# A change to a kernel

A Trainium2 kernel in raw Bass. Each change is traced through the code before it is run; then its result is given, and at the end why.

## The inputs

From the reference program:

~~~python
D_MODEL = 1024
BATCH = 1
SEQ = 256
DEPTH = 1
CHUNK = 64
N_META = 16
SB_BLOCK = 128
HEAD_DIM = 64
SB_HEADS = D_MODEL // 128
RW_HEADS = D_MODEL // 128
C_SB = SB_HEADS * HEAD_DIM
C_RW = RW_HEADS * HEAD_DIM
W_LORA = 64
A_LORA = 64
V_LORA = 32
G_LORA = 160
RW_COLS = 3 * C_RW + W_LORA + A_LORA + G_LORA
IN_COLS = 3 * C_SB + RW_COLS + 2 * D_MODEL
FFN_HIDDEN = ((8 * D_MODEL // 3 + 255) // 256) * 256
RMS_EPS = 1e-6
GN_EPS = 64e-5
DEPTH_2 = 2
N_MIX_HEADS = D_MODEL // HEAD_DIM
A_Q_HEADS = N_MIX_HEADS // 2
A_KV_HEADS = 2
B_Q_HEADS = N_MIX_HEADS - A_Q_HEADS
B_KV_HEADS = 2
MIX_WIDTH = (A_Q_HEADS + B_Q_HEADS) * HEAD_DIM
QA_W = A_Q_HEADS * HEAD_DIM
KVA_W = A_KV_HEADS * HEAD_DIM
QB_W = B_Q_HEADS * HEAD_DIM
KVB_W = B_KV_HEADS * HEAD_DIM
IN_WIDTH = QA_W + 2 * KVA_W + QB_W + 2 * KVB_W
SPLITS = [QA_W, QA_W + KVA_W, QA_W + 2 * KVA_W, QA_W + 2 * KVA_W + QB_W,
          QA_W + 2 * KVA_W + QB_W + KVB_W]
BLOCK = 128
WINDOW = 128
GRID_W = 64
def setup_inputs(seed=0):
    out = dict(first_inputs(seed))
    for name, value in second_inputs(seed + 1).items():
        if name != "x":
            out[name + "_2"] = value
    return out
def setup_inputs(seed=0):
    import zlib
    import numpy as np
    out = dict(_drawn_inputs(seed))
    spreads = {}
    factors = {'w_up': 3.917,
     'a0': 4.467,
     'k_k': 3.899,
     'k_a': 2.988,
     'ln_x_w': 3.396,
     'ln_x_b': 3.059,
     'qn_g_2': 8.0,
     'kn_g_2': 8.0,
     'sink_2': 8.0,
     'gn_a_g_2': 6.753,
     'gn_b_g_2': 7.287,
     'peer_u_2': 2.932}
    for name, (base, spread) in spreads.items():
        noise = np.random.default_rng([zlib.crc32(name.encode()), seed]).standard_normal(out[name].shape)
        drawn = base * np.exp(spread * noise) if base else spread * noise
        out[name] = __import__('jax').numpy.asarray(drawn.astype(out[name].dtype))
    for name, factor in factors.items():
        out[name] = (out[name] * factor).astype(out[name].dtype)
    return out
~~~

## The kernel

This version passes the check below. Parts that the changes do not touch are left out, as marked.

~~~python
from contextlib import ExitStack
import numpy as np
import concourse.bass as bass
from concourse import mybir
F32 = mybir.dt.float32
U32 = mybir.dt.uint32
F32R = mybir.dt.float32r
BF = mybir.dt.bfloat16
ALU = mybir.AluOpType
ACT = mybir.ActivationFunctionType
AXX = mybir.AxisListType.X
NT = 272
NQ = 256
RAW = 3
PARTS = 6
AHEAD = 2
UN = 1024
HU = 512
# ... lines 19 to 21 left out
CONST = {}
_o = 0
for _n, _w in (("ident", 128), ("cos", 128), ("sin", 128), ("negd", 512), ("iota", 128), ("tri", 128), ("ones", 128),
               ("bones", 128), ("zneg", 416), ("strict", 128), ("incl", 128), ("lv1", 128),
               ("lvT", 7 * 128), ("scan", NT)):
    CONST[_n] = (_o, _w)
    _o += _w
NCONST = _o
KEPT = CONST["tri"][0]
WORK = CONST["scan"][0] - KEPT
# ... lines 32 to 39 left out
def constants():
    c = np.zeros((128, NCONST), np.float32)
    def put(n, a):
        o, w = CONST[n]
# ... lines 44 to 61 left out
    put("lv1", lv[0].T)
# ... lines 63 to 67 left out
    co, si = np.cos(ang), np.sin(ang)
    cc = np.stack([co, co], 2).reshape(2, 128, 64).transpose(1, 0, 2)
    ss = np.stack([-si, si], 2).reshape(2, 128, 64).transpose(1, 0, 2)
    put("cos", cc)
# ... lines 72 to 74 left out
    put("negd", nd.reshape(2, 128, 256).transpose(1, 0, 2))
    put("iota", np.broadcast_to(f, (128, 128)))
    return c
class Signals:
    def __init__(self):
        self.sem, self.n, self.at = {}, {}, {}
        self.make = None
    def up(self, key, *steps, by=1):
        if self.make and key not in self.sem:
            self.sem[key] = self.make(key)
        self.n[key] = self.n.get(key, 0) + by
        for x in steps:
            assert self.make or x not in self.at, x
            assert not self.make or self.at[x] == (key, self.n[key]), x
            self.at[x] = (key, self.n[key])
        return self.sem.get(key), by
    def to(self, *step):
        assert not self.make or step in self.at, step
        return self.at.get(step, ("", 0))
    def now(self, key):
        return key, self.n[key]
class Waits:
    def __init__(self, e, s):
        self.e, self.s, self.past = e, s, {}
    def wait_ge(self, key, n):
        if self.s.make and n > self.past.get(key, 0):
            self.past[key] = n
            if key not in self.s.sem:
                self.s.sem[key] = self.s.make(key)
            self.e.wait_ge(self.s.sem[key], n)
# ... lines 105 to 107 left out
def stream(d):
    out = []
    both, pool, dve = ("dve", "pool"), ("pool", "pool"), ("dve", "dve")
    def add(name, src, cut=True, dims=None, low=both):
        out.append((name, src, cut, dims, low))
# ... lines 113 to 130 left out
    for l in range(2):
        for i in range(3):
            for g in range(4):
                src = d["w_in_2"][l, g * 256:(g + 1) * 256, i * 512:(i + 1) * 512]
                add(("win", l, i, g), src.rearrange("(k p) n -> p k n", p=128), dims=2,
# ... lines 136 to 145 left out
class Units:
    def __init__(self, m):
        self.m, self.i, self.cut_to = m, 0, 0
# ... lines 149 to 154 left out
        n = min(n, len(self.m.units))
        out = self.m.units[self.cut_to:n]
        self.cut_to = max(self.cut_to, n)
        return [u for u in out if u.cut]
class Unit:
    def __init__(self, m, i, name, src, cut, dims, low, g):
        self.i, self.name, self.src, self.cut = i, name, src, cut
        o = (i % RAW) * UN
        self.raw = m.raw[:, o:o + UN]
        self.slot = self.raw.rearrange("p (k n) -> p k n", k=dims) if dims else self.raw
        self.slot_key = f"raw{i % RAW}"
        self.g = (g, g + 1)
        self.low = low
        o = (g % PARTS) * HU
        self.hi2, self.lo2 = m.hi[:, o:o + UN], m.lo[:, o:o + UN]
        self.hi, self.lo, self.half = [], [], []
        for k in range(2):
            o = ((g + k) % PARTS) * HU
            self.hi.append(m.hi[:, o:o + HU])
            self.lo.append(m.lo[:, o:o + HU])
            self.half.append(self.raw[:, k * HU:(k + 1) * HU])
    def part(self, k):
        return self.hi[k], self.lo[k]
    def chunk(self, c):
# ... lines 179 to 186 stand in the diff
        self.units = []
        g = 0
        for i, (name, src, cut, dims, low) in enumerate(stream(d)):
            self.units.append(Unit(self, i, name, src, cut, dims, low, g))
            g += 2 if cut else 0
        ar = self.ar
        self.Hv = H[:, :].rearrange("p (t n) -> p t n", t=2)
        self.out = out.rearrange("b (t p) n -> p (b t) n", p=128)
        self.meta = ar(16192, 1024)[0:16, :]
        self.lora, self.gup, self.gup2 = ar(29000, 512), ar(29512, 512), ar(30024, 512)[0:32, :]
        self.nfin, self.bc, self.bc1 = ar(4096, 1024), ar(22000, 2048), ar(26624, 2048)
        self.XT = [T[n][:, :].rearrange("p (c t) -> p c t", c=8) for n in ("HTh", "HTl")]
        self.HT = [T[n][:, 0:2048].rearrange("p (c t) -> p c t", c=8) for n in ("HTh", "HTl")]
        self.scr = ar(0, 1024)
        self.xs = ar(1024, 3072).rearrange("p (i n) -> p i n", i=3)
        self.tok = ((self.meta, 16), (self.Hv[:, 0, :], 128), (self.Hv[:, 1, :], 128))
        self.one = self.C("ident").bitcast(BF)
        v4 = self.v4
        self.RW = ar(16192, 15 * NT).rearrange("p (i t) -> p i t", i=15)
        self.PBF = ar(20272, 4 * 273).rearrange("p (i t) -> p i t", i=4)
        self.DT = ar(30536, NT)
        self.TMP = [ar(21364 + i * T1, T1) for i in range(7)]
        self.SW, self.AA, self.KK, self.RN, self.CUM, self.KM, self.RK = (v4(t) for t in self.TMP)
        self.ATf, self.BTf, self.KTf, self.RTf = (ar(i * T1, T1) for i in range(4))
# ... lines 211 to 232 left out
        self.AC = [[T[n][:, i * 256:(i + 1) * 256] for n in ("WH", "WL")] for i in range(2)]
# ... lines 234 to 255 left out
        self.KS = ar(8192, 2048).rearrange("p (a n) -> p a n", a=16)
        at = [16384]
        def take(n, dt=F32):
            v = ar(at[0], n)
            at[0] += n
            return v if dt is F32 else v.bitcast(dt)
        self.V16 = take(512).rearrange("p (t a s) -> p t a s", t=2, a=16)
        self.IUf = take(512, U32)
        self.IU = self.IUf.rearrange("p (t a s) -> p t a s", t=2, a=16)
        self.I16f = take(512)
        self.TSf = take(256)
        self.TS = self.TSf.rearrange("p (t h s) -> p t h s", t=2, h=8)
        self.PUf = take(256, U32)
        self.PU = self.PUf.rearrange("p (t h s) -> p t h s", t=2, h=8)
        self.PA = take(512, U32)
        self.POSF = take(512)
        self.SEL = take(768).rearrange("p (w t s) -> p w t s", w=3, t=2)
        self.QB = [take(256) for _ in range(2)]
        self.REP = [take(256) for _ in range(2)]
        self.CAND = [take(256) for _ in range(2)]
        self.BIG = take(2048)
        self.E3 = self.BIG.rearrange("p (s a) -> p s a", a=16)
        self.E4 = self.BIG.rearrange("p (h s a) -> p h s a", h=8, a=16)
        self.GV = self.SEL[:, 2, :, :].rearrange("p t (h s) -> p (t h) s", h=8)
# ... lines 280 to 292 stand in the diff
        return self.arena[:, o:o + n]
    def v4(self, a):
        return a.rearrange("p (f t) -> p f t", f=4)
    def C(self, n):
        o, w = CONST[n]
        if n == "scan":
            return self.ar(32400, w)
        return self.cst[:, o:o + w] if o < KEPT else self.wk[:, o - KEPT:o - KEPT + w]
    def K(self, n, i):
        o, w = PACK[n]
        return self.pk[:, o + i:o + i + 1]
    def pair(self, of, *ix):
        return [x[ix] for x in of]
    def mat(self, i, k):
        n = BLK[i][1]
        return self.WM[i][0:n, k * 8 * n:(k + 1) * 8 * n].rearrange("p (h t) -> p h t", h=8)
    def mask(self, nm, n, hs, off=0):
        return self.C(nm)[0:n, off:off + n].unsqueeze(1).to_broadcast([n, hs, n])
    def parity(self, mv, par):
        return mv.rearrange("p (f two) t -> p f two t", two=2)[:, :, par, :]
    def heads(self, psum, n):
        return psum[0:n, 0:4 * n].rearrange("p (f t) -> p f t", f=4)
ALL = slice(None)
T1 = 4 * NT
M, A, S = ALU.mult, ALU.add, ALU.subtract
# ... lines 318 to 325 left out
PAR = [slice(0, 64), slice(64, 128)]
def tensor(e, s, m):
    w, units, PB = Waits(e, s), Units(m), m.PB
    free = {b: [] for b in range(8)}
# ... lines 330 to 336 left out
    def mm(o, l, r, start, stop):
        return e.matmul(o, l, r, start=start, stop=stop)
# ... lines 339 to 342 left out
    def tp(o, i):
        n = i.shape[0]
        return e.transpose(o, i, m.C("ident")[0:n, 0:n])
# ... lines 346 to 373 left out
        free[b] = [("xt", c)]
# ... lines 375 to 377 left out
        free[b] = [("shift_in", n)]
# ... lines 379 to 393 left out
        free[b] = [("q", f)]
    for f in range(4):
# ... lines 396 to 399 left out
        mm(PB[b][:, 0:NT], m.C("bones"), m.RN[:, f, :], True, True).then_inc(*s.up("heads_ps", ("kk_ps", f)))
        free[b] = [("kkn", f)]
    for f in range(4):
        b = projected(units.take("k", f), 128, 0, ("k_ps", f))
        free[b] = [("k", f)]
# ... lines 405 to 415 left out
        free[b] = [("vs", i)]
# ... lines 417 to 425 left out
        free[b] = [("zm", h)]
    def att_c(h):
        b = 3 + h % 3
        s0, s1, s2 = m.SPb[h][:, 0:256], m.SPb[h][:, 256:400], m.SPb[h][0:16, 400:416]
        tri, ones = m.C("tri"), m.C("ones")
# ... lines 431 to 438 left out
        free[b] = [("c2", h)]
# ... lines 440 to 452 left out
    for f in range(4):
# ... lines 454 to 456 left out
        mm(PB[b][:, 0:NT], m.C("bones"), m.RK[:, f, :], True, True).then_inc(*s.up("heads_ps", ("bv_ps", f)))
        free[b] = [("bv", f)]
# ... lines 459 to 465 left out
        free[b] = [("gt", f)]
    for a, src in enumerate((m.BT, m.KT, m.VR)):
        for i, (o, n) in enumerate(BLK):
            b = 4 + (a * 3 + i) % 2
            emptied(b)
            for f in range(4):
                x = tp(PB[b][0:n, f * 128:(f + 1) * 128], src[:, f, o:o + n])
# ... lines 473 to 488 left out
        free[b] = [("ysb", b)]
# ... lines 490 to 500 left out
        free[b] = [("ga", g)]
# ... lines 502 to 568 left out
        free[2] = [("u", i)]
# ... lines 570 to 597 left out
    for b in (4, 5):
        emptied(b)
        w.wait_ge(*s.to("yt", 2, 1))
        for k in range(2):
            x = mm(PB[b][:, k * 256:(k + 1) * 256], m.C("bones"), m.YT[:, 2 * (b - 4) + k, :], True, True)
        x.then_inc(*s.up("heads_ps", ("mean_ps", b)))
        free[b] = [("yc", b)]
# ... lines 605 to 607 left out
    for b in (6, 7):
        emptied(b)
        w.wait_ge(*s.to("yq"))
        for k in range(2):
            f = 2 * (b - 6) + k
            x = mm(PB[b][:, k * 256:(k + 1) * 256], m.C("bones"), m.YQ[:, f * 256:(f + 1) * 256], True, True)
        x.then_inc(*s.up("heads_ps", ("var_ps", b)))
        free[b] = [("var", b)]
# ... lines 616 to 632 left out
        free[bs[0]] = [("mixed", g, 1, 0)]
        free[bs[1]] = [("mixed", g, 1, 1)]
    def rows_product(take, lhsT, nk, ready, banks, name, late=None):
        for c in range(nk):
# ... lines 637 to 640 left out
            for hf in range(2):
                g = u.g[hf]
                for t in range(2):
# ... lines 644 to 650 left out
                    elif c == nk - 1:
# ... lines 652 to 658 left out
    def turned(tag, src, ready, chunks, nb, low=True):
        for c in chunks:
            b = 4 - nb + c % nb
            emptied(b)
            for t in range(2):
                w.wait_ge(*s.to(*ready(t, c // 4)))
                x = tp(PB[b][:, t * 128:(t + 1) * 128], src[:, t, c * 128:(c + 1) * 128])
# ... lines 666 to 677 left out
        free[b] = [("up", j)]
    def ffn_out(j):
        u = units.take("fout", j)
        for hf in range(2):
            g = u.g[hf]
            for t in range(2):
# ... lines 684 to 691 left out
                elif j == 21:
# ... lines 693 to 701 left out
    for l in range(2):
        turned(("in", l), m.Hv, lambda t, k: ("hn", 2 * l, t, k), range(8), 4, low=False)
        def project(i, b0, mid=None):
            for g in range(4):
                u = units.take("win", l, i, g)
                for k in range(2):
                    c = 2 * g + k
                    for t in range(2):
# ... lines 710 to 715 left out
                        elif c == 7:
# ... lines 717 to 785 left out
                     lambda c: ("turn", ("oa" if c < 4 else "ob", l), c), OB, ("wo_ps", l), late)
        emptied_by(OB, ("pre", l, 0))
        warm(2, 20)
        warm(3, 20)
        turned(("exp", l), m.Hv, lambda t, k: ("hn", 2 * l + 1, t, k), range(8), 4, low=False)
        def expert_product(u, b, step):
            emptied(b)
            product(u, PB[b][:, 0:256], lambda c: m.pair(m.HT, ALL, c, ALL), lambda c: ("turn", ("exp", l), c), step)
        def scores(a):
            b = 2 + a % 6
            emptied(b)
            w.wait_ge(*s.to("keys", l))
            w.wait_ge(*s.to("qe", l, a))
            for t in range(2):
                x = mm(PB[b][:, t * 128:(t + 1) * 128], m.QB[a % 2][:, t * 128:(t + 1) * 128], m.KS[:, a, :], True, True)
            x.then_inc(*s.up("peer_ps", ("key_ps", l, a)))
            free[b] = [("top", l, a)]
        for a in range(16):
            expert_product(units.take("wq", l, a), a % 2, ("qe_ps", l, a))
            free[a % 2] = [("qe", l, a)]
            if a:
                scores(a - 1)
        scores(15)
        def u_step(j):
# ... lines 810 to 824 stand in the diff
                for p in range(3):
                    emptied(p)
                    w.wait_ge(*s.to("sel", l))
                    for t in range(2):
                        x = tp(PB[p][:, t * 128:(t + 1) * 128], m.SEL[:, p, t, :])
# ... lines 830 to 840 stand in the diff
                for t in range(2):
                    b = OUT[t, hf]
                    emptied(b)
                    w.wait_ge(*s.to("lo", g))
                    w.wait_ge(*s.to("w_lo", l, j))
                    x = mm3(PB[b][:, :], [v[:, t * 128:(t + 1) * 128] for v in m.AC[j % 2]], u.part(hf), j == 0, j == 127)
                    if t == 1:
                        x.then_inc(*s.up("part", ("part", g), *([(("v_out", l), t, hf)] if j == 127 else []),
                                         *([("w_out", l, j)] if hf else [])))
                    elif j == 127:
                        x.then_inc(*s.up("part", (("v_out", l), t, hf)))
        emptied_by(OUT, ("pre", l, 1))
        if l == 0:
            warm(2, 25)
            warm(3, 25)
def scalar(e, s, m):
    w, units, PB, sm = Waits(e, s), Units(m), m.PB, m.sm
    def split_high(n):
        for u in units.ahead(n):
            for k in range(2):
                g = u.g[k]
                w.wait_ge(*s.to("raw", u.i))
                if g >= PARTS:
                    w.wait_ge(*s.to("part", g - PARTS))
                e.copy(u.hi[k], u.half[k]).then_inc(*s.up("hi", ("hi", g)))
# ... lines 866 to 878 left out
    e.dma_start(m.meta, m.d["meta_tokens"]).then_inc(*s.up("x_in", by=16))
    e.dma_start(m.Hv, m.d["x"].rearrange("b (t p) n -> p (b t) n", p=128)).then_inc(*s.up("x_in", ("x",), by=16))
    e.dma_start(m.pk[:, :], m.d["pack"]).then_inc(*s.up("pack_in", by=16))
    e.dma_start(m.C("ident"), m.d["consts"][:, 0:128]).then_inc(*s.up("pack_in", ("ident",), by=16))
# ... lines 883 to 890 left out
    e.dma_start(m.cst[:, 128:KEPT], m.d["consts"][:, 128:KEPT]).then_inc(*s.up("const_in", by=16))
    e.dma_start(m.wk[:, :], m.d["consts"][:, KEPT:KEPT + WORK]).then_inc(*s.up("const_in", by=16))
    e.dma_start(m.C("scan"), m.d["consts"][:, KEPT + WORK:NCONST]).then_inc(*s.up("const_in", ("const",), by=16))
# ... lines 894 to 900 left out
    def rw_tile(n):
# ... lines 902 to 906 left out
        e.copy(m.PBF[0:rows, k, 1:273], PB[b][0:rows, 0:NT]).then_inc(*s.up("shift_in", ("shift_in", n)))
# ... lines 908 to 933 left out
    for f in range(4):
# ... lines 935 to 937 left out
        e.copy(m.kT[:, f, 0:NT], PB[b][:, 0:NT]).then_inc(*s.up("qkv", ("k", f)))
# ... lines 939 to 943 left out
    for i, (b, o, n) in enumerate(VB):
        w.wait_ge(*s.to("v_ps"))
        e.copy(m.vS[0:n, i, :], PB[b][0:n, :]).then_inc(*s.up("qkv", ("vs", i)))
# ... lines 947 to 967 left out
    for f in range(4):
        b = bank()
        w.wait_ge(*s.to("gt_ps", f))
        e.copy(m.GT[:, f, :], PB[b][:, 0:256]).then_inc(*s.up("loras", ("gt", f)))
    for a in range(3):
        for i, (o, n) in enumerate(BLK):
            w.wait_ge(*s.to("nn_ps", a, i))
            e.copy(m.NN[0:n, a, i, :], PB[4 + (a * 3 + i) % 2][0:n, :]).then_inc(*s.up("rows", ("nn", a, i)))
# ... lines 976 to 982 left out
    for b in (6, 7):
        w.wait_ge(*s.to("ysb_ps", 7))
        src = PB[b][:, :].rearrange("p (f t) -> p f t", f=2)
        e.copy(m.YSB[:, 2 * (b - 6):2 * (b - 6) + 2, :], src).then_inc(*s.up("sticks", ("ysb", b)))
# ... lines 987 to 994 left out
    def level(i, lv):
        n = BLK[i][1]
        for q in range(2):
            b = q if i == 1 else 2 + q
            w.wait_ge(*s.to("p_ps", i, lv, q))
            e.copy(m.mat(i, Pk)[:, 4 * q:4 * q + 4, :], m.heads(PB[b], n)).then_inc(*s.up("powers", ("p", i, lv, q)))
# ... lines 1001 to 1005 left out
    for i in (1, 2):
# ... lines 1007 to 1009 left out
        for par in range(2):
            w.wait_ge(*s.to("yt_ps", i, par))
            src = PB[4 + par + 2 * (i - 1)][PAR[par], :].rearrange("p (f t) -> p f t", f=4)
            e.copy(m.YT[PAR[par], :, o - 16:o - 16 + n], src).then_inc(*s.up("outputs", ("yt", i, par)))
# ... lines 1014 to 1019 left out
    def mix(g):
        for k in range(2):
            w.wait_ge(*s.to("sum", g, k))
            e.copy(m.HT[0][:, 2 * g + k, :], m.mt[k][:, 0:256]).then_inc(*s.up("mix_hi", ("mh", g, k)))
# ... lines 1024 to 1039 left out
    def turned(tag, chunks, nb, gain=None):
        for c in chunks:
            p, h = PB[4 - nb + c % nb][:, 0:256], m.HT[0][:, c, :]
            w.wait_ge(*s.to("turn_ps", tag, c))
            x = e.copy(h, p) if gain is None else fn(h, p, ACT.Copy, scale=m.K(gain, c))
            x.then_inc(*s.up("turn_hi", ("turn_hi", tag, c)))
    def turned_biased(tag, gain, bias, prev):
        for c in range(8):
            p, h, ty = PB[c % 4][:, 0:256], m.HT[0][:, c, :], m.TY[c % 2]
            if c % 2:
# ... lines 1050 to 1052 left out
                elif prev:
# ... lines 1054 to 1056 left out
            e.copy(h, ty).then_inc(*s.up("turn_hi", ("turn_hi", tag, c)))
# ... lines 1058 to 1061 left out
    def ffn_in(j):
# ... lines 1063 to 1071 left out
        e.copy(m.AC[j % 2][0], m.SG[j % 2]).then_inc(*s.up("act_hi", ("act_hi", j)))
# ... lines 1073 to 1085 left out
    for l in range(2):
# ... lines 1087 to 1092 left out
        for t in range(2):
            w.wait_ge(*s.to("pj_ps", l, 0, t))
            w.wait_ge(*s.to("pj_free", l))
            e.copy(m.PJ[:, t, 0:512], PB[4 + t][:, :]).then_inc(*s.up("qkv2", ("pj", l, 0, t)))
# ... lines 1097 to 1102 left out
        for t in range(2):
            w.wait_ge(*s.to("pj_ps", l, 1, t))
            e.copy(m.PJ[:, t, 512:768], PB[6 + t][:, 0:256]).then_inc(*s.up("qkv2", ("pv", l, t), *([("va", l)] if t else [])))
        qb = [m.QP[:, t, 640:1152].rearrange("p (j k e) -> p k j e", j=4, k=2) for t in range(2)]
        for t in range(2):
            src = PB[6 + t][:, 256:512].rearrange("p (j e) -> p j e", j=4)
            e.copy(qb[t][:, 0, :, :], src).then_inc(*s.up("qkv2", ("pj", l, 1, t)))
# ... lines 1110 to 1115 left out
        for t in range(2):
            w.wait_ge(*s.to("pj_ps", l, 2, t))
            src = PB[t][:, 0:256].rearrange("p (j e) -> p j e", j=4)
            e.copy(qb[t][:, 1, :, :], src).then_inc(*s.up("qkv2"))
            e.copy(m.QP[:, t, 1152:1280], PB[t][:, 256:384]).then_inc(*s.up("qkv2", *([("qb", l)] if t else [])))
            e.copy(m.PJ[:, t, 1408:1536], PB[t][:, 384:512]).then_inc(*s.up("qkv2", ("pj", l, 2, t), *([("vb", l)] if t else [])))
        def at_scores(h):
            g, hh, b, i = h // 8, h % 8, h % 2, h % 3
            src = m.WS[i] if g else PB[b][:, :]
            sv = src.rearrange("p (t k) -> p t k", t=2)
# ... lines 1126 to 1136 left out
        for h in range(18):
            if h < 16:
                at_scores(h)
            if 9 <= h <= 16:
                w.wait_ge(*s.to("pt_ps", l, h - 1))
                w.wait_ge(*s.to("pv_ps", l, h - 4))
                e.copy(m.PT[(h - 1) % 3], PB[2 + (h - 1) % 2][:, :]).then_inc(*s.up("soft", ("pt", l, h - 1)))
            if h == 15:
                w.wait_ge(*s.to("o_ms", l, 0))
                fn(m.s16[:, :, 0:8], m.v16[:, :, 0:8], ACT.Sqrt).then_inc(*s.up("roots", ("o_root", l, 0)))
        turned(("oa", l), range(4), 2, f"gn{l}")
        take("wo", l, 0)
        w.wait_ge(*s.to("o_ms", l, 1))
        fn(m.s16[:, :, 8:16], m.v16[:, :, 8:16], ACT.Sqrt).then_inc(*s.up("roots", ("o_root", l, 1)))
        for c in range(1, 4):
            take("wo", l, c)
        turned(("ob", l), range(4, 8), 2, f"gn{l}")
        for c in range(4, 8):
            take("wo", l, c)
        norm_root(2 * l + 1)
        turned_biased(("exp", l), f"g1{l}", f"b1{l}", ("in", l))
        for a in range(16):
            take("wq", l, a)
            w.wait_ge(*s.to("qe_ps", l, a))
            if a > 1:
# ... lines 1162 to 1169 stand in the diff
            fn(m.AW[:, j, :], PB[4 + j % 4][:, 0:256], ACT.Gelu).then_inc(*s.up("acts", ("act", l, j)))
        for j in range(64):
            u_step(j)
            if j == 34:
                w.wait_ge(*s.to("gv", l))
                fn(m.GV, m.GV, ACT.Exp).then_inc(*s.up("soft", ("gexp", l)))
            if j == 40:
                for p in range(3):
                    w.wait_ge(*s.to("it_ps", l, p))
                    e.copy(m.IT[p], PB[p][:, 0:256]).then_inc(*s.up("picked", ("it", l, p)))
        for q in range(64):
            u_step(64 + q)
        def w_split(j):
            w.wait_ge(*s.to("gated", l, 0, 63) if j < 64 else s.to("gated", l, 64, 63))
            if j > 1:
                w.wait_ge(*s.to("w_out", l, j - 2))
            e.copy(m.AC[j % 2][0], m.AW[:, j, :]).then_inc(*s.up("w_hi", ("w_hi", l, j)))
        w_split(0)
        for j in range(128):
            take("v", l, j)
            if j + 1 < 128:
                w_split(j + 1)
        norm_root(2 * l + 2)
    for t, k in HALVES:
        cs = slice(k * 512, (k + 1) * 512)
        w.wait_ge(*s.to("y_out", t, k))
        e.dma_start(m.out[:, t, cs], m.Hv[:, t, cs]).then_inc(*s.up("out", ("out", t, k), by=16))
    w.wait_ge(*s.to("out", 1, 1))
    e.nop()
def vector(e, s, m):
    w, units, PB, sm, C, K = Waits(e, s), Units(m), m.PB, m.sm, m.C, m.K
    latest = ["setup"]
    tt = e.tensor_tensor
    def up(key, *steps):
        latest[0] = key
        return s.up(key, *steps)
    def own():
        w.wait_ge(*s.now(latest[0]))
# ... lines 1208 to 1256 left out
    for f in range(4):
        e.tensor_tensor_scan(m.CUM[:, f, :], C("scan"), m.SW[:, f, :], 0.0, M, A).then_inc(*up("decay"))
# ... lines 1259 to 1263 left out
    tt(cv, cv, m.CM.unsqueeze(3).to_broadcast([128, 4, 2, 128]), S).then_inc(*up("decay"))
# ... lines 1265 to 1306 left out
    def att_z(h):
        w.wait_ge(*s.to("z_ps", h))
        own()
        tt(m.ZM[h], PB[h % 3][:, 0:416], C("zneg"), A).then_inc(*up("logits", ("zm", h)))
# ... lines 1311 to 1383 left out
    for i in range(3):
# ... lines 1385 to 1397 left out
        if i < 2:
            src = PB[3][:, 0:256].rearrange("p (f v) -> p f v", f=4)
            w.wait_ge(*s.to("st_ps", i))
            own()
            if i:
                tt(m.ST, m.ST, src, A).then_inc(*up("states"))
                own()
                src = m.ST
            tt(m.ST, src, m.SC[:, :, i:i + 1].to_broadcast([128, 4, 64]), M).then_inc(*up("states", ("st", i)))
# ... lines 1407 to 1516 left out
    def layer_norm(n, src, name, piece=None):
        def stats(t, k):
            w.wait_ge(*s.to(name, t, k))
            e.bn_stats(m.ST6[:, t, k, :], src[:, t, k * 512:(k + 1) * 512]).then_inc(*up("stats"))
# ... lines 1521 to 1534 left out
        for t, k in HALVES:
            cs = slice(k * 512, (k + 1) * 512)
            x = ts(m.Hv[:, t, cs], src[:, t, cs], m.MV[:, t, 0:1], sm[:, 102 + t:103 + t], S, M)
# ... lines 1538 to 1546 left out
    e.tensor_copy(m.IOT, C("iota").unsqueeze(2).to_broadcast([128, 128, 4])).then_inc(*up("setup"))
    own()
    for l in range(2):
# ... lines 1550 to 1566 left out
        def scale(t, h0, h1, o, root):
# ... lines 1568 to 1574 left out
            tt(q3, heads(PJ[:, t, cs], n), m.rs[:, t, h0:h1].unsqueeze(2).to_broadcast([128, n, 64]), M).then_inc(*up("rope"))
            w.wait_ge(*s.to("lora"))
            own()
            tt(q3, q3, m.bcs[:, o:o + 64].unsqueeze(1).to_broadcast([128, n, 64]), M).then_inc(*up("rope"))
        def rotate(t, h0, h1):
            n = h1 - h0
            cs = slice(64 * h0, 64 * h1)
            co = C("cos")[:, t * 64:(t + 1) * 64]
            sx = C("sin")[:, t * 64:(t + 1) * 64].rearrange("p (a s i) -> p a s i", a=2, s=2)
            q5 = QK[:, t, cs].rearrange("p (h a s i) -> p h a s i", h=n, a=2, s=2)
            r5 = QR[:, t, cs].rearrange("p (h a s i) -> p h a s i", h=n, a=2, s=2)
            own()
            for si in range(2):
                for a in range(2):
                    x = tt(r5[:, :, a, si, :], q5[:, :, a, 1 - si, :], sx[:, a, si, :].unsqueeze(1).to_broadcast([128, n, 16]), M)
                    x.then_inc(*up("rope"))
            own()
            q3 = heads(QK[:, t, cs], n)
            tt(q3, q3, co.unsqueeze(1).to_broadcast([128, n, 64]), M).then_inc(*up("rope"))
        def q_sum():
            own()
            for t in range(2):
                qp = QP[:, t, 0:512].rearrange("p (j k e) -> p k j e", j=4, k=2)
                q3, r3 = heads(QK[:, t, 0:512], 8), heads(QR[:, t, 0:512], 8)
                for k in range(2):
                    js = slice(4 * k, 4 * k + 4)
                    tt(qp[:, k, :, :], q3[:, js, :], r3[:, js, :], A).then_inc(*up("rope", *([("qa", l)] if t and k else [])))
        def k_sum():
            own()
            for t in range(2):
                tt(QP[:, t, 512:640], QK[:, t, 512:640], QR[:, t, 512:640], A).then_inc(*up("rope", *([("ka", l)] if t else [])))
        def turn_tile(f):
# ... lines 1607 to 1612 stand in the diff
        squares(0, 0, 8, "pj", l, 0, 0)
        squares(1, 0, 8, "pj", l, 0, 1)
        mean(0, 8, "q_ms")
        take("win", l, 1, 1)
        scale(0, 0, 8, o, "q_root")
        take("win", l, 1, 2)
        rotate(0, 0, 8)
        scale(1, 0, 8, o, "q_root")
        take("win", l, 1, 3)
        rotate(1, 0, 8)
        q_sum()
        take("win", l, 2, 0)
        squares(0, 8, 10, "pv", l, 0)
        squares(1, 8, 10, "pv", l, 1)
        mean(8, 10, "k_ms")
        take("win", l, 2, 1)
        scale(0, 8, 10, o + 64, "k_root")
        take("win", l, 2, 2)
        rotate(0, 8, 10)
        scale(1, 8, 10, o + 64, "k_root")
        take("win", l, 2, 3)
        rotate(1, 8, 10)
        k_sum()
        for f in range(5):
            turn_tile(f)
        ts(m.sk8, m.bcs[:, o + 128:o + 136], 8.0, None, M).then_inc(*up("scores"))
        def at_scores(h):
            g, hh, b, i = h // 8, h % 8, h % 2, h % 3
            src = PB[b][:, :]
# ... lines 1642 to 1649 stand in the diff
            e.tensor_reduce(m.mxv[:, h, :], src.rearrange("p (t k) -> p t k", t=2), AXX, ALU.max).then_inc(*up("scores"))
            own()
            if g:
                tt(m.mxv[:, h, :], m.mxv[:, h, :], m.sk8[:, hh:hh + 1].to_broadcast([128, 2]), ALU.max).then_inc(*up("scores"))
                own()
            ts(m.nmx[:, h, :], m.mxv[:, h, :], -0.125, None, M).then_inc(*up("scores", ("nmx", l, h)))
        def h8(a):
            return a.rearrange("p (h e) -> p h e", h=8)
        def over(g):
            dg = m.den[:, 8 * g:8 * g + 8, :]
            own()
            if g:
                w.wait_ge(*s.to("snk", l, 15))
                tt(dg, dg, m.snk[:, 8:16, :], A).then_inc(*up("heads"))
                own()
            w.wait_ge(*s.to("px", l, 8 * g + 7))
            e.reciprocal(dg, dg).then_inc(*up("heads"))
        def values(g, t):
            b, cs = 4 + 2 * g + t, slice(g * 512, (g + 1) * 512)
            w.wait_ge(*s.to("pv_ps", l, 8 * g + 7))
            own()
            dg = m.den[:, 8 * g:8 * g + 8, t:t + 1].to_broadcast([128, 8, 64])
            tt(h8(m.O[:, t, cs]), h8(PB[b][:, :]), dg, M).then_inc(*up("heads", ("o", l, b)))
            if g:
# ... lines 1674 to 1686 left out
        def head_norm(g, t):
            cs, hs = slice(g * 512, (g + 1) * 512), slice(g * 8, g * 8 + 8)
            own()
            x = tt(h8(m.OS[:, t, cs]), h8(m.O[:, t, cs]), m.s16[:, t, hs].unsqueeze(2).to_broadcast([128, 8, 64]), M)
            x.then_inc(*up("heads", ("os", l, g, t)))
        for h in range(18):
# ... lines 1693 to 1703 left out
            elif h in (11, 12):
                values(0, h - 11)
            elif h in (13, 14):
                head_mean(0, h - 13)
            elif h == 15:
                head_root(0)
            elif h > 15:
# ... lines 1711 to 1735 left out
        def top16(jobs, n, *steps):
            for v, _, src, _ in jobs:
                e.max(v[:, 0:8], src).then_inc(*up("top"))
            own()
            for v, i, src, _ in jobs:
                e.max_index(i[:, 0:8], v[:, 0:8], src).then_inc(*up("top"))
            for v, _, src, rest in jobs:
                e.match_replace(rest[:, 0:n], v[:, 0:8], src, -3.0e38).then_inc(*up("top"))
# ... lines 1744 to 1762 left out
        def pairs(h):
            own()
            for t in range(2):
                cv = m.CAND[t].rearrange("p (a b) -> p a b", a=16)
                va = m.V16[:, t, 2 * h, :].unsqueeze(2).to_broadcast([128, 16, 16])
                vb = m.V16[:, t, 2 * h + 1, :].unsqueeze(1).to_broadcast([128, 16, 16])
# ... lines 1769 to 1778 left out
        def pick(i, t, p):
            own()
            if i == 0:
                o = p * 256 + t * 128
                x = tt(m.E3, m.POSF[:, o:o + 128].unsqueeze(2).to_broadcast([128, 128, 16]),
                       C("iota")[:, 0:16].unsqueeze(1).to_broadcast([128, 128, 16]), ALU.is_equal)
            elif i == 1:
                iv = m.I16f.rearrange("p (t h w s) -> p t h w s", t=2, h=8, w=2)[:, t, :, p, :]
                x = tt(m.E4, m.E4, iv.unsqueeze(2).to_broadcast([128, 8, 16, 16]), M)
            else:
                x = e.tensor_reduce(m.SEL[:, p, t, :], m.E3, AXX, A)
            x.then_inc(*up("places"))
        def gate_values():
            tv = m.TSf.rearrange("p (g s) -> p g s", g=16)
            own()
            tt(m.GV, tv, tv[:, :, 0:1].to_broadcast([128, 16, 16]), S).then_inc(*up("places", ("gv", l)))
        def gate_sums():
            w.wait_ge(*s.to("gexp", l))
            e.tensor_reduce(m.GS, m.GV, AXX, A).then_inc(*up("places"))
            own()
            e.reciprocal(m.GS, m.GS).then_inc(*up("places"))
            own()
            tt(m.GV, m.GV, m.GS.unsqueeze(2).to_broadcast([128, 16, 16]), M).then_inc(*up("places", ("sel", l)))
        def gate_parts():
            w.wait_ge(*s.to("it", l, 2))
            own()
            e.tensor_copy(m.GP[:, 0, :], m.IT[2]).then_inc(*up("places"))
            for p in range(2):
                own()
                tt(m.IT[2], m.IT[2], m.GP[:, p, :], S).then_inc(*up("places"))
# ... lines 1809 to 1834 stand in the diff
                pairs(j)
            elif j == 8:
                places()
            elif j < 33 and j % 2:
                i = (j - 9) // 2
                pick(i % 3, i // 6, i // 3 % 2)
            elif j == 34:
                gate_values()
            elif j == 35:
# ... lines 1844 to 1855 stand in the diff
            w.wait_ge(*s.to("w_hi", l, j))
            tt(m.AC[j % 2][1], m.AW[:, j, :], m.AC[j % 2][0].bitcast(F32), S).then_inc(*s.up("w_low", ("w_lo", l, j)))
# ... lines 1858 to 1866 stand in the diff
                w_low(j + 1)
            if j < 63:
                gated(j, 64)
            take("v", l, j)
        layer_norm(2 * l + 2, m.FP, ("pre", l, 1), residual(m.FP, ("pre", l, 1), OUT, ("v_out", l), ("exp", l)))
    w.wait_ge(*s.to("bc", 4))
    for t, k in HALVES:
        cs, bs = slice(k * 512, (k + 1) * 512), slice(1024 + k * 512, 1536 + k * 512)
        if (t, k) != (1, 0):
            w.wait_ge(*s.to("hn", 4, t, k))
            tt(m.Hv[:, t, cs], m.Hv[:, t, cs], m.BC2[:, cs], M).then_inc(*up("last"))
            own()
            tt(m.Hv[:, t, cs], m.Hv[:, t, cs], m.BC2[:, bs], A).then_inc(*up("last", ("y_out", t, k)))
def gpsimd(e, s, m):
    w, units = Waits(e, s), Units(m)
    tt = e.tensor_tensor
    def split_low(n):
        for u in units.ahead(n):
            for k in range(2):
                g = u.g[k]
                if u.low[k] == "pool":
                    w.wait_ge(*s.to("hi", g))
                    tt(u.lo[k], u.half[k], u.hi[k].bitcast(F32), S).then_inc(*s.up("lo_pool", ("lo", g)))
# ... lines 1890 to 1892 left out
    def spread(n, bc, g, b):
        e.dma_start(bc[:, 0:1024], g.partition_broadcast(128)).then_inc(*s.up(f"bc{n}", by=16))
        e.dma_start(bc[:, 1024:2048], b.partition_broadcast(128)).then_inc(*s.up(f"bc{n}", ("bc", n), by=16))
    d = m.d
    e.dma_start(m.lora, d["lora"]).then_inc(*s.up("lora_in", by=16))
    e.dma_start(m.gup, d["g_up"][0, 0:128, :]).then_inc(*s.up("lora_in", by=16))
    e.dma_start(m.gup2, d["g_up"][0, 128:160, :]).then_inc(*s.up("lora_in", by=16))
    e.dma_start(m.bcs[:, :], d["bcs"]).then_inc(*s.up("lora_in", ("lora",), by=16))
# ... lines 1901 to 1914 left out
    e.dma_start(m.nfin, d["norm_final"].partition_broadcast(128)).then_inc(*s.up("nfin_in", ("nfin",), by=16))
# ... lines 1916 to 1921 left out
    w.wait_ge(*s.to("nfin"))
    spread(0, m.bc, d["ln_in_g_2"], d["ln_in_b_2"])
    for l in range(2):
        w.wait_ge(*s.to("turn", ("in", l), 7))
        spread(2 * l + 1, m.bc1, d["ln1_g_2"][l], d["ln1_b_2"][l])
        for i in range(3):
            for g in range(4):
                take("win", l, i, g)
        for t in range(2):
            w.wait_ge(*s.to("o", l, 4 + t))
            tt(m.OS[:, t, 0:512], m.O[:, t, 0:512], m.O[:, t, 0:512], M).then_inc(*s.up("head_squares", ("o_sq", l, 0, t)))
        for c in range(8):
            take("wo", l, c)
        w.wait_ge(*s.to("turn", ("ob", l), 7))
        e.dma_start(m.ar(8192, 2048), d["keysT"][l]).then_inc(*s.up(f"keys{l}", ("keys", l), by=16))
        for a in range(16):
            take("wq", l, a)
        for j in range(128):
            take("u", l, j)
        for j in range(128):
            take("v", l, j)
            if j == 108:
                w.wait_ge(*s.to("w_lo", l, 104))
# ... lines 1945 to 1952 stand in the diff
    w.wait_ge(*s.to("y_gain"))
# ... lines 1954 to 1959 stand in the diff
            if before.cut:
                w.wait_ge(*s.to("lo", before.g[0]))
                w.wait_ge(*s.to("lo", before.g[1]))
            else:
                name, g = before.name
                w.wait_ge(*s.to("side_ps", g, 1 if name == "rwo" else 0, 1))
# ... lines 1966 to 1971 stand in the diff
        def sb(name, cols, dt=F32):
            return ctx.enter_context(nc.sbuf_tensor(name, [128, cols], dt))
        T = {"arena": sb("arena", 32768), "raw": sb("raw", RAW * UN), "hi": sb("hi", PARTS * HU, F32R),
             "lo": sb("lo", PARTS * HU, F32R),
             "H": sb("H", 2048), "HTh": sb("HTh", 8 * NT, F32R),
             "HTl": sb("HTl", 8 * NT, F32R), "WH": sb("WH", 512, F32R), "WL": sb("WL", 512, F32R),
# ... lines 1978 to 1984 stand in the diff
        s.n = {}
        s.make = lambda key: ctx.enter_context(nc.semaphore(f"s_{key}"))
        block = ctx.enter_context(nc.Block())
        @block.tensor
        def _(e):
            tensor(e, s, m)
        @block.scalar
        def _(e):
            scalar(e, s, m)
        @block.vector
        def _(e):
            vector(e, s, m)
        @block.gpsimd
        def _(e):
            gpsimd(e, s, m)
        @block.sync
        def _(e):
            sync(e, s, m)
def tiles(w):
    k, n = w.shape
    return np.ascontiguousarray(w.reshape(k // 128, 128, n // 128, 128).transpose(2, 1, 0, 3)).reshape(n // 128, 128, k)
def arrange(x):
    f = np.float32
    w = np.asarray(x["w_in"])[0]
    col = lambda v: np.asarray(v).reshape(-1, 128).T
# ... lines 2010 to 2030 left out
    mu[:, 0:14] = m[0:1792].reshape(14, 128).T
# ... lines 2032 to 2041 left out
    a["consts"] = constants()
# ... lines 2043 to 2054 left out
def kernel(**inputs):
# ... lines 2056 to 2059 left out
    d = {n: nc.dram_tensor(f"in_{n}", a.shape, mybir.dt.from_np(a.dtype), kind="ExternalInput").ap()
         for n, a in arrays.items()}
    out = nc.dram_tensor("out_0", (1, 256, 1024), F32, kind="ExternalOutput").ap()
# ... lines 2063 to 2065 left out
~~~

## The check

Each version is built for the chip and then run in the instruction-level simulator with its race detector on. The run must end, and the outputs must be finite and agree with the reference within bounds. A version can fail by a data race, a semaphore race, a deadlock, NaN or inf, wrong values, a read of memory that it has not written, or a refusal by the build. The simulator fills memory that was never written with NaN and refuses most reads of bytes that still belong to an earlier tile. The race detector takes semaphore waits and drains, with what follows from them, as order. Queue order serves between TensorE's matmuls and transposes, except in the row-tile case below; on another engine it does not order a compute instruction's write after an earlier compute instruction's read, whatever the distance. It also counts as data races, when nothing orders them, two engines on one PSUM bank and 32-partition quadrant, reads included; two matmuls from different row tiles of one tiling mode into one bank and quadrant; and two Pool instructions in which different Q7 cores both read or both write the same 16 partitions, the cores being counted from each operand's start partition. A wait on an engine's compute instruction covers its earlier compute instructions. Most reads of SBUF or PSUM bytes last written under another tensor's name are refused, padding included.

## Change 1, to the kernel above

~~~diff
--- before.py
+++ after.py
@@ -179,8 +179,8 @@
         o = (c % 4) * 128
         return self.hi[c // 4][:, o:o + 128], self.lo[c // 4][:, o:o + 128]
 class Memory:
-    def __init__(self, T, PB, d, out):
-        self.T, self.PB, self.d = T, PB, d
+    def __init__(self, T, PB, d, out, kept):
+        self.T, self.PB, self.d, self.kept = T, PB, d, kept
         self.raw, self.hi, self.lo = T["raw"], T["hi"], T["lo"]
         arena, H, sm = T["arena"], T["H"], T["sm"]
         self.arena, self.H, self.sm, self.wk, self.cst, self.pk, self.bcs = arena, H, sm, T["wk"], T["cst"], T["pk"], T["bcs"]
@@ -280,13 +280,16 @@
         self.GS = sm[:, 164:180]
         wk = self.wk
         self.AW = arena[:, :].rearrange("p (j t) -> p j t", j=128)
-        lent = self.C("negd")
-        self.IT = [wk[:, 0:128].bitcast(BF), lent[:, 0:128].bitcast(BF), wk[:, 1664:1920]]
+        o = CONST["cos"][0]
+        self.lent, self.lent_src = self.cst[:, o:o + 768], d["consts"][:, o:o + 768]
+        self.IT = [wk[:, 0:128].bitcast(BF), self.lent[:, 0:128].bitcast(BF), wk[:, 1024:1280]]
         self.GP = wk[:, 128:512].bitcast(BF).rearrange("p (w t) -> p w t", w=3)
         self.IOT = wk[:, 512:768].bitcast(BF).rearrange("p (n k) -> p n k", k=4)
-        self.O1 = [wk[:, o:o + 256].bitcast(BF).rearrange("p (n k) -> p n k", k=4) for o in (768, 1024)]
-        self.O2 = lent[:, 128:256].bitcast(BF).rearrange("p (n k) -> p n k", k=4)
-        self.GO = [wk[:, o:o + 384].bitcast(BF).rearrange("p (w n k) -> p w n k", w=3, k=4) for o in (1280, 1664)]
+        self.O1 = wk[:, 768:1024].bitcast(BF).rearrange("p (n k) -> p n k", k=4)
+        self.O2 = self.lent[:, 128:384].bitcast(BF).rearrange("p (n k) -> p n k", k=4)
+        self.GO = wk[:, 1024:1792].bitcast(BF).rearrange("p (w n k) -> p w n k", w=3, k=4)
+        self.GS1 = [wk[:, 1792:2048], self.lent[:, 384:640]]
+        self.GL = [wk[:, 768 + i * 256:1024 + i * 256] for i in range(4)]
         self.BC2 = self.AW[:, 96:104, :].rearrange("p j t -> p (j t)")
         self.FP = self.AW[:, 8:16, :].rearrange("p j t -> p (j t)").rearrange("p (t n) -> p t n", t=2)
     def ar(self, o, n):
@@ -810,15 +813,15 @@
             b = 4 + j % 4
             expert_product(units.take("u", l, j), b, ("u_ps", l, j))
             free[b] = [("act", l, j)]
-        def g_mm(q, j0):
+        def g_mm(q):
             b = q % 4
             emptied(b)
-            w.wait_ge(*s.to("go", l, j0, q))
+            w.wait_ge(*s.to("go", l, q))
             for k in range(4):
                 for p in range(3):
-                    x = mm(PB[b][:, k * 64:(k + 1) * 64], m.O1[q % 2][:, :, k], m.GO[q % 2][:, p, :, k], p == 0, p == 2)
-            x.then_inc(*s.up("peer_ps", ("g_ps", l, j0, q)))
-            free[b] = [("gated", l, j0, q)]
+                    x = mm(PB[b][:, k * 128:(k + 1) * 128], m.O1[:, :, k], m.GO[:, p, :, k], p == 0, p == 2)
+            x.then_inc(*s.up("peer_ps", ("g_ps", l, q)))
+            free[b] = [("gated", l, 0, q), ("kept", l, q)]
         for j in range(64):
             u_step(j)
             if j == 40:
@@ -830,11 +833,9 @@
                     x.then_inc(*s.up("turn_ps", ("it_ps", l, p)))
                     free[p] = [("it", l, p)]
         for q in range(64):
-            g_mm(q, 0)
+            g_mm(q)
             u_step(64 + q)
         for j in range(128):
-            if j < 64:
-                g_mm(j, 64)
             u = units.take("v", l, j)
             for hf in range(2):
                 g = u.g[hf]
@@ -1162,8 +1163,16 @@
                 w.wait_ge(*s.to("key_ps", l, a - 2))
             w.wait_ge(*s.to("turn", ("exp", l), 7))
             e.copy(m.QB[a % 2], PB[a % 2][:, 0:256]).then_inc(*s.up("queries", ("qe", l, a)))
+        def keep(q):
+            w.wait_ge(*s.to("g_ps", l, q))
+            if q > 1:
+                w.wait_ge(*s.to("stored", l, q - 2))
+            src = PB[q % 4][:, :].rearrange("p (t j) -> p t j", t=4)[:, :, 64:128]
+            e.copy(m.GS1[q % 2].rearrange("p (t j) -> p t j", t=4), src).then_inc(*s.up("kept", ("kept", l, q)))
         def u_step(j):
             take("u", l, j)
+            if j >= 64:
+                keep(j - 64)
             w.wait_ge(*s.to("u_ps", l, j))
             if j >= 64:
                 w.wait_ge(*s.to("gate_parts", l))
@@ -1607,6 +1616,8 @@
             w.wait_ge(*s.to("qt_ps", l, f))
             e.tensor_copy(m.QT[:, f, :], PB[2 + f % 2][:, 0:256]).then_inc(*up("tiles", ("qt", l, f)))
         o = 136 * l
+        if l:
+            w.wait_ge(*s.to("lent"))
         for g in range(4):
             take("win", l, 0, g)
         take("win", l, 1, 0)
@@ -1642,8 +1653,6 @@
             w.wait_ge(*s.to("score_ps", l, h))
             own()
             if g:
-                if l:
-                    w.wait_ge(*s.to("negd"))
                 stt(m.WS[i], C("negd"), 8.0 * 2.0 ** -(hh + 1), src, M, A).then_inc(*up("scores"))
                 own()
                 src = m.WS[i]
@@ -1809,26 +1818,29 @@
                 own()
                 x = e.tensor_copy(m.GP[:, p + 1, :], m.IT[2])
                 x.then_inc(*up("places", *([("gate_parts", l)] if p else [])))
-        def onehots(q, j0):
+        def onehots(q):
             t4 = slice(4 * q, 4 * q + 4)
+            own()
+            i2 = m.IT[1][:, t4].unsqueeze(1).to_broadcast([128, 128, 4])
+            tt(m.O2, m.IOT, i2, ALU.is_equal).then_inc(*up("onehots", ("o2", l, q)))
+            if q:
+                w.wait_ge(*s.to("g_ps", l, q - 1))
             i1 = m.IT[0][:, t4].unsqueeze(1).to_broadcast([128, 128, 4])
-            i2 = m.IT[1][:, t4].unsqueeze(1).to_broadcast([128, 64, 4])
-            own()
-            tt(m.O2, m.IOT[:, j0:j0 + 64, :], i2, ALU.is_equal).then_inc(*up("onehots", ("o2", l, j0, q)))
-            if q > 1:
-                w.wait_ge(*s.to("g_ps", l, j0, q - 2))
-            elif j0:
-                w.wait_ge(*s.to("g_ps", l, 0, 62 + q))
-            tt(m.O1[q % 2], m.IOT, i1, ALU.is_equal).then_inc(*up("onehots"))
-            w.wait_ge(*s.to("o2", l, j0, q))
-            x = tt(m.GO[q % 2], m.O2.unsqueeze(1).to_broadcast([128, 3, 64, 4]),
-                   m.GP[:, :, t4].unsqueeze(2).to_broadcast([128, 3, 64, 4]), M)
-            x.then_inc(*up("onehots", ("go", l, j0, q)))
+            tt(m.O1, m.IOT, i1, ALU.is_equal).then_inc(*up("onehots"))
+            w.wait_ge(*s.to("o2", l, q))
+            x = tt(m.GO, m.O2.unsqueeze(1).to_broadcast([128, 3, 128, 4]),
+                   m.GP[:, :, t4].unsqueeze(2).to_broadcast([128, 3, 128, 4]), M)
+            x.then_inc(*up("onehots", ("go", l, q)))
         def gated(q, j0):
             av = m.AW[:, j0:j0 + 64, 4 * q:4 * q + 4]
             w.wait_ge(*s.to("act", l, j0 + 63))
-            w.wait_ge(*s.to("g_ps", l, j0, q))
-            tt(av, av, PB[q % 4][:, 0:256].rearrange("p (t j) -> p j t", t=4), M).then_inc(*s.up("gated", ("gated", l, j0, q)))
+            if j0:
+                gv = m.GL[q % 4].rearrange("p (t j) -> p j t", t=4)
+                w.wait_ge(*s.to("returned", l, q))
+            else:
+                gv = PB[q % 4][:, :].rearrange("p (t j) -> p j t", t=4)[:, 0:64, :]
+                w.wait_ge(*s.to("g_ps", l, q))
+            tt(av, av, gv, M).then_inc(*s.up("gated", ("gated", l, j0, q)))
         for j in range(64):
             take("u", l, j)
             if j < 8:
@@ -1844,12 +1856,10 @@
                 gate_sums()
             elif j == 40:
                 gate_parts()
-                onehots(0, 0)
+                onehots(0)
         for q in range(64):
             if q < 63:
-                onehots(q + 1, 0)
-            else:
-                onehots(0, 64)
+                onehots(q + 1)
             gated(q, 0)
             take("u", l, 64 + q)
         def w_low(j):
@@ -1858,9 +1868,7 @@
         w.wait_ge(*s.to("gated", l, 0, 63))
         w_low(0)
         for j in range(128):
-            if j < 63:
-                onehots(j + 1, 64)
-            elif j == 63:
+            if j == 63:
                 gated(63, 64)
                 w.wait_ge(*s.to("gated", l, 64, 63))
             if j + 1 < 128:
@@ -1945,8 +1953,7 @@
                 w.wait_ge(*s.to("w_out", l, 108))
                 spread(2 * l + 2, m.BC2, d["ln2_g_2"][l], d["ln2_b_2"][l])
                 if l == 0:
-                    o = CONST["negd"][0]
-                    e.dma_start(m.C("negd"), d["consts"][:, o:o + 512]).then_inc(*s.up("negd_in", ("negd",), by=16))
+                    e.dma_start(m.lent, m.lent_src).then_inc(*s.up("lent_in", ("lent",), by=16))
     w.wait_ge(*s.to("bc", 4))
     w.wait_ge(*s.to("hn", 4, 1, 0))
     tt(m.Hv[:, 1, 0:512], m.Hv[:, 1, 0:512], m.BC2[:, 0:512], M).then_inc(*s.up("last_pool", ("y_gain",)))
@@ -1954,6 +1961,13 @@
     tt(m.Hv[:, 1, 0:512], m.Hv[:, 1, 0:512], m.BC2[:, 1024:1536], A).then_inc(*s.up("last_pool", ("y_out", 1, 0)))
 def sync(e, s, m):
     w = Waits(e, s)
+    def store(l, q):
+        w.wait_ge(*s.to("kept", l, q))
+        e.dma_start(m.kept[l, q], m.GS1[q % 2]).then_inc(*s.up(f"stored{q % 2}", ("stored", l, q), by=16))
+    def bring(l, q):
+        w.wait_ge(*s.to("stored", l, q))
+        w.wait_ge(*(s.to("gated", l, 64, q - 4) if q > 3 else s.to("g_ps", l, 63)))
+        e.dma_start(m.GL[q % 4], m.kept[l, q]).then_inc(*s.up(f"returned{q % 4}", ("returned", l, q), by=16))
     for i, u in enumerate(m.units):
         if i >= RAW:
             before = m.units[i - RAW]
@@ -1966,6 +1980,13 @@
         elif i:
             w.wait_ge(*s.to("x"))
         e.dma_start(u.slot, u.src).then_inc(*s.up(u.slot_key, ("raw", i), by=16))
+        if u.name[0] in ("u", "v") and len(u.name) == 3:
+            l = u.name[1]
+            n = u.name[2] + (128 if u.name[0] == "v" else 0)
+            if 68 <= n < 132:
+                store(l, n - 68)
+            if 132 <= n < 196:
+                bring(l, n - 132)
 def program(nc, d, out):
     ctx = ExitStack()
     with ctx:
@@ -1978,7 +1999,8 @@
              "cst": sb("cst", KEPT), "pk": sb("pk", NPACK), "bcs": sb("bcs", 272), "wk": sb("wk", WORK),
              "sm": sb("sm", 256)}
         PB = [ctx.enter_context(nc.psum_tensor(f"pb{i}", [128, 512], F32)) for i in range(8)]
-        m = Memory(T, PB, d, out)
+        kept = nc.dram_tensor("kept", (2, 64, 128, 256), F32).ap()
+        m = Memory(T, PB, d, out, kept)
         s = Signals()
         for engine in (tensor, scalar, vector, gpsimd, sync):
             engine(Counting(), s, m)
~~~

### Trace

1. Hunks, in order.
- `Memory.__init__` gains `kept`.
- The lent area becomes `cst[:, 128:896]` (cos, sin, negd). `IT[2]`, `O1`, `O2` and `GO` move and become single. `GS1` (2 slots) and `GL` (4 slots) are new.
- `g_mm(q)` writes 4 × 128 columns of bank `q % 4`. Its release list becomes `gated` and `kept`.
- The second `g_mm` series inside the v loop goes.
- Scalar gains `keep(q)`: PSUM bank `q % 4` to `GS1`, semaphore `kept`.
- Vector waits `lent` at l = 1 in place of `negd`. `onehots` loses `j0`. `gated` reads `GL` for j0 = 64.
- Pool reloads 768 columns in place of 512.
- Sync gains `store` and `bring` through a DRAM tensor, with semaphores `stored0/1` and `returned0..3`.

2. Layout. The CONST offsets are ident 0, cos 128, sin 256, negd 384, iota 896, tri 1024. So KEPT = 1024 and WORK = 3104 − 1024 = 2080. `lent` is cst 128..896, which leaves ident and iota alone.
In `wk`: IT[0] 0..128, GP 128..512, IOT 512..768, O1 768..1024 (512 bf16 = 128×4), GO 1024..1792 (1536 bf16 = 3×128×4), GS1[0] 1792..2048. This ends below 2080.
In `lent`: IT[1] 0..128, O2 128..384, GS1[1] 384..640. The overlaps left are IT[2] with GO, and GL[0..3] with O1 and GO.

3. Does GO overwrite IT[2] while it is still read? `gate_parts` reads IT[2] last in `e.tensor_copy(m.GP[:, p + 1, :], m.IT[2])`, which ups `places`. `onehots(0)` begins with `own()`, a wait on that latest count. Closed by `own()`.

4. Does GL land on O1/GO while matmuls still read them? `bring(l, 0..3)` waits `s.to("g_ps", l, 63)`, the last matmul of the series. From q = 4 it waits `gated(l, 64, q-4)`, the previous reader of that slot. In layer 1 the one-hots are written after vector has waited `gated(l, 64, 63)`. Ordered.

5. One-hot reuse with single buffers. O1 and GO of trip q follow `w.wait_ge(*s.to("g_ps", l, q - 1))`. O2 is read only by the GO product on the same engine, and the next `own()` covers that product because it ups `onehots`. At q = 0, l = 1 no g_ps wait is needed, since vector has already waited layer 0's `gated(0, 64, 63)`, which follows `returned(0, 63)`, which follows g_ps 63. Holds.

6. PSUM shapes. Four groups of 128 columns fill exactly 512 fp32, one bank. Each group ends before the next begins, so the start of a later group clears bits only and leaves finished data in place. By the Trainium skill's PSUM page ("PSUM — Partial Sum Buffer"), a `first_mm` clears `has_written` bits and not data. Values survive. `keep` takes columns 64:128 of each group, `gated(q, 0)` takes 0:64; both are [128, 4, 64] in effect and match `av` after the rearrange.

7. Staging semaphores. `store(q)` and `store(q+2)` share `stored{q%2}`. `keep(q+2)` waits `stored(q)` before it ups `kept(q+2)`, on which `store(q+2)` waits, so only one increment is in flight. `returned{q%4}` for q and q+4 is separated by `gated(l, 64, q)`, which waits `returned(l, q)`. Neither wait is ambiguous. The DRAM read in `bring` follows `stored(l, q)` on the same row `kept[l, q]`, so it reads written bytes.

8. The reload of `lent`. Pool waits `w_lo(l, 104)`, which vector issues at j = 103, after `gated(63, 64)` at j = 63. That one waits `returned(63)`, which follows `stored(63)`, so the last GS1[1] store has been read. O2 and IT[1] are finished by then too. Layer 1 waits `lent` before its first use of cos. Closed by `w.wait_ge(*s.to("lent"))`.

9. Can sync stall the weight stream? `store(q)` sits after unit u/v number 68+q. `keep(q)` comes after scalar's `take("u", l, 64 + q)`; with AHEAD = 2 that should need raw data no later than about 67+q, already issued. `bring(q)` sits after v unit 4+q, whose slot needs the low half of v unit q+1. Vector reaches `gated(q, 64)` after `take("v", l, q-1)`, which with two ahead reaches q+1. The exact reach of `take` is in left-out lines, so this is not fully closed. The offsets 68 and 132 fit that reach, and no cycle shows in the printed lines.

10. The new shared PSUM reader: what orders `keep(q)` on scalar against `gated(q, 0)` on vector? Both read bank `q % 4` over all 128 partitions. Scalar: `w.wait_ge(*s.to("g_ps", l, q))`, for q > 1 also `stored(l, q - 2)`, then `e.copy(... src)` with `src = PB[q % 4]`. Vector: `w.wait_ge(*s.to("act", l, j0 + 63))` and `w.wait_ge(*s.to("g_ps", l, q))`, then `tt(av, av, gv, M)` with `gv` from `PB[q % 4]`. Disjoint columns do not help. The same PSUM page counts ScalarE against VectorE on one bank and quadrant, reads with reads, as a collision.

11. Trip q = 0 by hand. Scalar runs `u_step(63)`, which ups `act(l, 63)`, then `take("u", l, 64)` and `keep(0)`, which waits g_ps(0) and reads bank 0. Vector runs `onehots(1)`, which waits g_ps(0) before O1, then `gated(0, 0)`, which waits `act(l, 63)` and reads bank 0. `act(l, 63)` precedes `keep(0)` on scalar, so it does not cover that copy. Scalar's `keep(0)` has no wait on `gated`.

12. Is there an indirect path? Towards vector: a `kept(0)` edge would have to reach vector before `gated(0, 0)`. `kept(0)` is consumed by `store(0)` and by tensor's `emptied` for g_mm(4), both too late. Vector's earlier takes need high halves, which scalar splits in takes before `keep(0)`. Towards scalar: `gated(0, 0)` is consumed at g_mm(4) and in `w_split`, later than `keep(0)`. Scalar's split for unit 66 needs tensor's use of unit 63 and low halves from vector's earlier takes, none after `gated(0, 0)`.

13. Trip q = 30 uses bank 2. `keep(30)` waits `stored(28)`, which follows `kept(28)` and so orders nothing against `gated(30, 0)`. g_mm(30) waited `gated(0, 26)` and `kept(26)`, which only protects tensor's overwrite. q = 63 on bank 3 is the same. All 64 trips leave the pair unordered, in both layers.

14. New operands. The ScalarE copy from PSUM to SBUF in fp32 is a permitted path. DMAs touch only SBUF and DRAM. `nc.dram_tensor("kept", ...)` names no kind; the Trainium skill does not say whether that needs one.

15. Weighing. Layout, staging semaphores and the reload of `lent` hold; the stall question of step 9 rests partly on unseen lines. Steps 10 to 13 give an unordered ScalarE read and VectorE read of one bank and all quadrants from q = 0 of layer 0. That is before any `bring`, and on every schedule, since no wait joins them. The forecast is a data race in PSUM between `keep(0)` and `gated(0, 0)`.

Verdict before the run: it fails with a data race (chance of passing: 6 in 100).

### Result

The version failed with a data race.

~~~text
PsumBankConflict: PSUM bank conflict (core 0): Activation READ(pb0) and the earlier DVE READ(pb0) both use PSUM bank 0, partitions 0-31, and nothing orders them: the earlier instruction is DVE instruction #1005 and engine Activation is only synchronized with DVE instructions through #999.
Prior Instruction I-25643 : DVE TensorTensor wait:S[s_acts]>=64 out=[dt.float32@arena_set:[[32768, 128], [256, 64], [1, 4]]] in=[dt.float32@arena_set:[[32768, 128], [256, 64], [1, 4]], dt.float32@pb0_set:[[512, 128], [1, 64], [128, 4]]] op=AluOpType.mult  update:S[s_gated]++1
Current Instruction I-20439 : ACT TensorCopy wait:S[s_peer_ps]>=17 out=[dt.float32@wk_set+1792:[[2080, 128], [1, 256]]] in=[dt.float32@pb0_set+64:[[512, 128], [128, 4], [1, 64]]]  update:S[s_kept]++1
~~~

## Trying a fix

Steps 10 and 11 found it: the earlier read is DVE #1005, `gated(0, 0)`. The ACT copy from `pb0_set+64` is `keep(0)`, whose `s_peer_ps>=17` counts 16 `key_ps` plus `g_ps` 0. ACT knows DVE only through #999. `keep(q)` needs a wait on `gated(l, 0, q)`.

~~~diff
--- before.py
+++ after.py
@@ -1165,4 +1165,5 @@
             e.copy(m.QB[a % 2], PB[a % 2][:, 0:256]).then_inc(*s.up("queries", ("qe", l, a)))
         def keep(q):
+            w.wait_ge(*s.to("gated", l, 0, q))
             w.wait_ge(*s.to("g_ps", l, q))
             if q > 1:
~~~

The wait orders every ScalarE copy after the VectorE read of its bank. Vector reaches `gated(q, 0)` after `take("u", l, 63 + q)` and `g_ps` of q, and needs `act` 63; scalar supplies its share before `keep(q)`, so no cycle appears. `emptied` already holds the overwrite back for both readers. The risk left is a hidden fault in the untested DRAM round trip, or a stall over the left-out reach of `take`. Chance of passing: 82 in 100.

The patched version passed the check.

The pass confirms that the added wait orders the two readers and that its run ends. It gives up the chance for ScalarE's copy to run before or beside the multiply of the same trip. With `kept` now after `gated`, the entry `("gated", l, 0, q)` in `free[b]` and the `g_ps` wait in `keep` are redundant. A wait in `gated` on the copy would also join the pair. The patched version was not run on a chip.

## Why change 1 failed

The rule, stated by the check, counts two engines on one bank and quadrant as a data race when nothing orders them, reads included; the Trainium skill's PSUM page counts two engines there at once as a collision, reads included. Before the change `gated` was the only reader of these results.

A chip would be harmed if the reads overlap: the PSUM page measured ScalarE reads against VectorE reads raising `PSUM_COLLISION`, mostly with wrong data. This kernel on a chip: not run.

The trace in hindsight. The forecast was right. Steps 10 and 11 decided it.

Step 6 is loose in "both are [128, 4, 64] in effect": that holds for the columns taken, four groups of 64. `keep` reads them as [128, 4, 64], while `gated` uses `p j t`, and the message prints `[1, 64], [128, 4]`, which is [128, 64, 4], matching `av`.

Two smaller slips change nothing in the verdict. Step 1 says that `IT[2]`, `O1`, `O2` and `GO` become single, but only `O1` and `GO` had two buffers before, and `O1` keeps its first place at 768. Step 2's list of overlaps omits `IT[2]` (wk 1024..1280) with `GL[1]`, which has the same columns.

Step 9, and the split and take reasoning in step 12, rested on left-out lines. The patched version keeps the sync offsets and the `kept` tensor and runs to its end, which settles the stall doubt of step 9 for its own wait order and the missing `kind` of step 14. Step 13's later trips are not shown by the message, which names q = 0 only.

To carry over. When a change adds a second engine that accesses a PSUM bank and quadrant another engine already accesses, even if both only read, look for a wait, direct or through a chain of waits, from one access to the other; a shared wait on the producing matmul and disjoint columns do not order them.
